# A change to a kernel

A Trainium2 kernel in Tile. Each change is traced through the code before it is run; then its result is given, and at the end why.

## The inputs

From the reference program:

~~~python
D_MODEL = 1024
BATCH = 1
SEQ = 1024
DEPTH = 2
GRID_W = 64
CTX_LEN = 256
N_EVEN = (DEPTH + 1) // 2
N_ODD = DEPTH // 2
D_FF = -(-8 * D_MODEL // (3 * 256)) * 256
RMS_EPS = 1e-6
FOURIER_CH = D_MODEL // 2
FOURIER_GROUPS = 4
FOURIER_GDIM = FOURIER_CH // FOURIER_GROUPS
HY_CH = D_MODEL - FOURIER_CH
HY_ORDER = 2
HY_SHORT = 3
HY_BANDS = 16
HY_EMB = 1 + 2 * HY_BANDS
HY_FILTER_HID = 64
HY_FAST_DECAY = 0.3
HY_SLOW_DECAY = 1.5
HY_DECAY_TARGET = 1e-2
AB_IN = FOURIER_CH + (HY_ORDER + 1) * HY_CH
NA_HEADS = 16
NA_HEAD_DIM = D_MODEL // NA_HEADS
NA_KH_MAX = 8
NA_KW = 16
NA_QCOLS = NA_KW
NA_KCOLS = 2 * NA_KW
kernel_name = "hybrid_fnet_hyena_natten_dit"
_drawn_inputs = setup_inputs
def setup_inputs(seed: int = 0) -> dict:
    key = jax.random.key(seed)
    ks = jax.random.split(key, 26)
    D = D_MODEL
    def nrm(k, shape, s):
        return jax.random.normal(k, shape, jnp.float32) * s
    return {
        "x": nrm(ks[0], (BATCH, SEQ, D), 1.0),
        "c": nrm(ks[1], (BATCH, D), 1.0),
        "ctx": nrm(ks[2], (BATCH, CTX_LEN, D), 1.0),
        "c_ctx": nrm(ks[3], (D,), 1.0),
        "ada_w": nrm(ks[4], (DEPTH, D, 6 * D), 0.5 * D ** -0.5),
        "ada_b": nrm(ks[5], (DEPTH, 6 * D), 0.02),
        "norm1_g": 1.0 + nrm(ks[6], (DEPTH, D), 0.02),
        "norm2_g": 1.0 + nrm(ks[7], (DEPTH, D), 0.02),
        "ffn_w_gate": nrm(ks[8], (DEPTH, D, D_FF), D ** -0.5),
        "ffn_w_up": nrm(ks[9], (DEPTH, D, D_FF), D ** -0.5),
        "ffn_w_down": nrm(ks[10], (DEPTH, D_FF, D), D_FF ** -0.5),
        "ab_w_in": nrm(ks[11], (N_EVEN, D, AB_IN), D ** -0.5),
        "ab_w_out": nrm(ks[12], (N_EVEN, FOURIER_CH + HY_CH, D), D ** -0.5),
        "hy_conv_w": nrm(ks[13], (N_EVEN, HY_SHORT, (HY_ORDER + 1) * HY_CH), HY_SHORT ** -0.5),
        "hy_conv_b": nrm(ks[14], (N_EVEN, (HY_ORDER + 1) * HY_CH), 0.02),
        "hy_f_w1": nrm(ks[15], (N_EVEN, HY_EMB, HY_FILTER_HID), HY_EMB ** -0.5),
        "hy_f_b1": nrm(ks[16], (N_EVEN, HY_FILTER_HID), 0.02),
        "hy_f_freq": 1.0 + nrm(ks[17], (N_EVEN, HY_FILTER_HID), 0.02),
        "hy_f_w2": nrm(ks[18], (N_EVEN, HY_FILTER_HID, HY_FILTER_HID), HY_FILTER_HID ** -0.5),
        "hy_f_b2": nrm(ks[19], (N_EVEN, HY_FILTER_HID), 0.02),
        "hy_f_w3": nrm(ks[20], (N_EVEN, HY_FILTER_HID, 2 * HY_ORDER * HY_CH), HY_FILTER_HID ** -0.5),
        "hy_bias": nrm(ks[21], (N_EVEN, HY_ORDER, HY_CH), 0.5),
        "na_w_qkv": nrm(ks[22], (N_ODD, D, 3 * D), D ** -0.5),
        "na_w_out": nrm(ks[23], (N_ODD, D, D), D ** -0.5),
        "na_rpb": nrm(ks[24], (N_ODD, NA_HEADS, 2 * NA_KH_MAX - 1, 2 * NA_KW - 1), 0.1),
        "final_g": 1.0 + nrm(ks[25], (D,), 0.02),
    }
def setup_inputs(seed=0):
    import zlib
    import numpy as np
    out = dict(_drawn_inputs(seed))
    spreads = {}
    factors = {'norm1_g': 8.0,
     'norm2_g': 6.653,
     'hy_conv_b': 8.0,
     'hy_f_w1': 3.333,
     'hy_f_b1': 8.0,
     'hy_f_freq': 8.0,
     'hy_f_w2': 2.947,
     'hy_f_b2': 8.0,
     'hy_f_w3': 3.165,
     'na_rpb': 8.0,
     'final_g': 2.813}
    for name, (base, spread) in spreads.items():
        noise = np.random.default_rng([zlib.crc32(name.encode()), seed]).standard_normal(out[name].shape)
        drawn = base * np.exp(spread * noise) if base else spread * noise
        out[name] = __import__('jax').numpy.asarray(drawn.astype(out[name].dtype))
    for name, factor in factors.items():
        out[name] = (out[name] * factor).astype(out[name].dtype)
    return out
~~~

## The kernel

This version passes the check below. Parts that the changes do not touch are left out, as marked.

~~~python
import math
from contextlib import ExitStack
import numpy as np
import concourse.bass as bass
import concourse.tile as tile
from concourse import mybir
from concourse.masks import make_identity
F32 = mybir.dt.float32
F32R = mybir.dt.float32r
F16 = mybir.dt.float16
AF = mybir.ActivationFunctionType
ALU = mybir.AluOpType
AX = mybir.AxisListType.X
MUL, ADD, SUB, MAX, MIN = ALU.mult, ALU.add, ALU.subtract, ALU.max, ALU.min
P = 128
D = 1024
KB = D // P
LAT = 1024
CTX = 256
NFB = 22
HC = 512
NEG = -1.0e30
EPS = 1e-6
PCS = (2, 0, 1)
# ... lines 25 to 32 stand in the diff
    u = _f32(x).view(np.uint32).astype(np.int64)
    return ((((u + 0x7FF + ((u >> 12) & 1)) >> 12) << 12).astype(np.uint32)).view(np.float32)
def _hilo(x64):
    h = _hi(_f32(x64))
    return h, _f32(x64 - h.astype(np.float64))
def _parts16(x64):
    h = x64.astype(np.float16)
    return h, (x64 - h.astype(np.float64)).astype(np.float16)
def _lin(a, b, n):
    f = np.float32
    st = (np.arange(n, dtype=f) * f(1.0 / (n - 1))).astype(f)
    r = (f(a) * (f(1) - st) + f(b) * st).astype(f)
    r[-1] = f(b)
    return r
def _blk(m):
    kk, n = m.shape
    return m.reshape(kk // P, P, n).transpose(1, 0, 2)
def hyena_consts(L):
    f = np.float32
    H = L // 2
    nb = H // P
# ... lines 54 to 56 left out
    z = np.concatenate([t01[:, None], np.cos(ang.astype(np.float64)).astype(f),
                        -np.sin(ang.astype(np.float64)).astype(f)], axis=1).astype(f)
# ... lines 59 to 61 left out
    lo = math.log(1e-2) / 1.5
    hi = math.log(1e-2) / 0.3
# ... lines 64 to 77 left out
    sc = np.ones((1, H))
    sc[0, 0] = 0.5
# ... lines 80 to 91 left out
        for j, part in enumerate(_parts16(m)):
# ... lines 93 to 95 left out
    return dict(za=z[ia].T, zb=z[ib].T, wa=wa, wb=wb, ff=fwd(ff, False), vf=fwd(vf, True), vi=inv)
def fourier_consts(L):
    H = L // 2
    nb = H // P
    sl = np.concatenate([np.arange(0, H, 2), np.arange(1, H, 2)])
# ... lines 101 to 104 left out
def make_consts():
# ... lines 106 to 115 left out
    _, c, s, _ = fourier_consts(LAT)
    fc = np.zeros((2, 4, 2, P, 512), np.float32)
    for i, m in enumerate((c, s)):
        for j, part in enumerate(_hilo(m)):
            fc[i, :, j] = part.reshape(4, P, 512)
    out["fc_l"] = fc
    _, c, s, _ = fourier_consts(CTX)
    fc = np.zeros((3, 2, P, 256), np.float32)
    for j in range(2):
        ch, sh = _hilo(c)[j], _hilo(s)[j]
# ... lines 126 to 130 left out
    for t, L in (("l", LAT), ("c", CTX)):
        g = np.concatenate([np.cos(cc), np.sin(cc)], axis=1) / math.sqrt(L * P)
        h, lo = _hilo(g)
        out["cg_" + t] = np.stack([h, lo])
# ... lines 135 to 145 left out
class Act:
    def __init__(self):
        self.t = {}
    def put(self, part, b, pc, ap):
        self.t[(part, b, pc)] = ap
    def ap(self, part, b, pc):
        if pc > 2:
            return self.t[(part, b, 1)][:, (pc - 3) * 256:(pc - 2) * 256]
        return self.t[(part, b, pc)]
class Builder:
    def __init__(self, ctx, tc, a, out, taps=None, stop=None):
        self.tc, self.nc, self.a, self.out = tc, tc.nc, a, out
        self.taps, self.stop = taps, stop
# ... lines 159 to 165 stand in the diff
        self.pp = ent(tc.tile_pool(name="pp", bufs=6, space=bass.MemoryType.PSUM))
        self.pq = ent(tc.tile_pool(name="pq", bufs=2, space=bass.MemoryType.PSUM))
        self.dr = ent(tc.tile_pool(name="dr", bufs=1, space=bass.MemoryType.DRAM))
        self.k = self.mk = self.pk = 0
        self.banks = 8
        self.sq = {}
    def nm(self, s):
        self.k += 1
        return f"{s}_{self.k}"
    def S4(self, dt=F32, w=1024):
# ... lines 176 to 181 stand in the diff
            return self.TK(dt, w)
        return self.pt.tile([P, w], dt, tag="t", name=self.nm("t"))
    def TK(self, dt=F32, w=512):
        return self.pko.tile([P, w], dt, tag="tk", name=self.nm("tk"))
    def PS(self):
        self.pk = (self.pk + 1) % self.banks
        return self.PQ() if self.pk >= 6 else self.pp.tile([P, 512], F32, tag="ps", name=self.nm("ps"))
    def PQ(self):
        return self.pq.tile([P, 512], F32, tag="pq", name=self.nm("pq"))
    def C(self, w, dt=F32, p=P):
        return self.cp.tile([p, w], dt, name=self.nm("c"), tag=self.nm("ct"))
    def DR(self, shape):
        return self.dr.tile(shape, F32, name=self.nm("d"), tag=self.nm("dt"))
    def ld(self, out, in_):
        self.nc.sync.dma_start(out, in_)
    def ldr(self, out, in_):
        self.nc.gpsimd.dma_start(out, in_)
    def tap(self, name, ap):
        if self.taps is not None and name in self.taps:
# ... lines 201 to 203 left out
    def mm(self, o, l, r, st, sp):
        self.nc.tensor.matmul(o, l, r, start=st, stop=sp)
    def split(self, src, hi, lo, pool=False):
        nc = self.nc
        self.last_hi = nc.scalar.copy(hi, src).ins
        eng = nc.gpsimd if pool else nc.vector
        eng.tensor_tensor(lo, src, hi.bitcast(F32), SUB)
    def weights(self, src, w=1024, cut=False, keep=None):
        st = self.pw.tile([P, 1024], F32, tag="ws", name=self.nm("ws"))
        if keep:
            hi, lo = keep
        else:
            hi = self.pw.tile([P, 1024], F32R, tag="wh", name=self.nm("wh"))
            lo = self.pw.tile([P, 1024], F32R, tag="wl", name=self.nm("wl"))
        self.ld(st.rearrange("p (n k) -> p n k", n=4) if cut else st[:, :w], src)
        self.split(st[:, :w], hi[:, :w], lo[:, :w])
        return hi, lo
    def mat(self, w, dt=F32R):
        self.mk ^= 1
        return self.pw.tile([P, w], dt, tag=("wh", "wl")[self.mk], name=self.nm("mat"))
    def cmat(self, w, src, view=None, small=False):
        if small:
            st, m = self.S2(F16), self.S2(F32R, w)
# ... lines 227 to 229 left out
        st = self.pw.tile([P, w], F16, tag="ws", name=self.nm("cs"))
# ... lines 231 to 234 left out
    def lin(self, wh, wl, off, ks, x, pcs, view=lambda x: x):
        acc = {pc: self.PS() for pc in pcs}
        n = len(ks)
        for i, kb in enumerate(ks):
            sl = slice(off + i * P, off + (i + 1) * P)
            for w, part in ((wh, 0), (wh, 1), (wl, 0)):
                for pc in pcs:
                    self.mm(acc[pc][:, :WID[pc]], w[:, sl], view(x.ap(part, kb, pc)),
                            i == 0 and w is wh and part == 0, i == n - 1 and w is wl)
        return acc
    def new_act(self, pcs=PCS, wide=True, blocks=range(KB)):
        act = Act()
        for pc in (0, 1):
            for b in blocks if pc in pcs else ():
                if wide:
                    t = self.S4(F32R)
                    act.put(0, b, pc, t[:, :512])
                    act.put(1, b, pc, t[:, 512:])
                else:
                    act.put(0, b, pc, self.S2(F32R))
                    act.put(1, b, pc, self.S2(F32R))
        if 2 in pcs:
            bl = list(blocks)
            for i in range(0, len(bl), 2):
                for part in (0, 1):
                    t = self.S2(F32R)
                    for j in range(2):
                        act.put(part, bl[i + j], 2, t[:, j * 256:(j + 1) * 256])
        return act
    def setup(self):
        nc, a = self.nc, self.a
        self.ident = self.C(P)
        make_identity(nc, self.ident)
        self.ones = self.C(P)
        nc.vector.memset(self.ones, 1.0)
        self.eps = self.C(1)
        nc.vector.memset(self.eps, EPS)
        self.mask = self.C(4)
        self.ld(self.mask, a["mask"])
        self.gs = self.C(40)
        self.ld(self.gs, a["gs"])
    def ada_begin(self):
        nc, a = self.nc, self.a
# ... lines 278 to 289 stand in the diff
        for nb in range(m * 8, m * 8 + 8):
            if where == "s2":
                st = [self.S2(), self.S2()]
                for j in (0, 1):
                    self.ld(st[j], a["ada_w"][l, nb, :, j * 512:(j + 1) * 512])
            else:
                t = self.mat(1024, F32) if where == "mat" else self.pw.tile([P, 1024], F32, tag="ws",
                                                                            name=self.nm("aw"))
                self.ld(t, a["ada_w"][l, nb])
                st = [t[:, :512], t[:, 512:]]
            for c in reversed(conds):
# ... lines 301 to 307 stand in the diff
        sl = slice(m * 8, m * 8 + 8)
        for c in conds:
            t = self.ada[(l, c)]
            nc.vector.tensor_tensor(t[:, sl], t[:, sl], self.adab[:, l * 48 + m * 8:l * 48 + m * 8 + 8], ADD)
            if m in (1, 4):
                g = (0 if m == 1 else 2) + l
                nc.vector.scalar_tensor_tensor(t[:, sl], t[:, sl], 1.0, self.gs[:, g * 8:g * 8 + 8], op0=ADD, op1=MUL)
    def ada_col(self, l, pc, m, b):
        return self.ada[(l, 1 if pc == 2 else 0)][:, m * 8 + b:m * 8 + b + 1]
    def square(self, x, b, pc):
        nc = self.nc
        w = WID[pc]
        t = self.TK()
        nc.scalar.activation(t[:, :w], x, AF.Square)
        if b == 0:
            self.sq[pc] = [t[:, :w]]
        else:
            acc = self.sq[pc][0]
            nc.vector.tensor_tensor(acc, acc, t[:, :w], ADD)
    def squares_pool(self, x, w):
        nc = self.nc
        for b in range(KB):
            nc.scalar.activation(x[b], x[b], AF.Square)
            if b % 4:
                nc.gpsimd.tensor_tensor(x[b & 4], x[b & 4], x[b], ADD)
        return [x[0][:, :w], x[4][:, :w]]
    def rms(self, pc):
        return self.rms_rest(self.sq.pop(pc), WID[pc], self.T())
# ... lines 336 to 339 left out
        ps = bank()
# ... lines 341 to 344 left out
        r = self.pt.tile([P, 4], F32, tag="rs", name=self.nm("rs"))
        nc.scalar.activation(r[:, :n], ps[:, :2 * n].rearrange("p (j t) -> p j t", t=2)[:, :, 0], AF.Sqrt,
                             scale=1.0 / D, bias=self.eps)
        self.recip = nc.vector.reciprocal(r[:, :n], r[:, :n]).ins
# ... lines 349 to 351 left out
        ps = bank()
# ... lines 353 to 355 left out
    def norm_block(self, x, b, pc, l, m, act, r):
        nc = self.nc
        w = WID[pc]
        sh, sc = self.ada_col(l, pc, m, b), self.ada_col(l, pc, m + 1, b)
        t = self.T()
        nc.vector.scalar_tensor_tensor(t[:, :w], x[b], sc, r[:, :w], op0=MUL, op1=MUL)
        hi, lo = act.ap(0, b, pc), act.ap(1, b, pc)
        nc.scalar.activation(hi, t[:, :w], AF.Identity, bias=sh)
        nc.vector.scalar_tensor_tensor(lo, t[:, :w], sh, hi.bitcast(F32), op0=ADD, op1=SUB)
    def norm(self, h, pcs, l, m, act):
        rs = [self.rms(pc) for pc in pcs]
        for pc, r in zip(pcs, rs):
            for b in range(KB):
                self.norm_block({b: h.ap(0, b, pc)}, b, pc, l, m, act, r)
# ... lines 370 to 398 left out
        for sq, c0, cw in (("l", 0, 512), ("c", 512, 128)):
# ... lines 400 to 415 left out
        nb = 4 if sq == "l" else 1
        w3, st = {}, []
# ... lines 418 to 456 left out
        nb = 4 if sq == "l" else 1
        acc = self.S2()
# ... lines 459 to 536 left out
        ps = self.PS()
# ... lines 538 to 551 left out
        for pc in (0, 1, 2):
# ... lines 553 to 569 left out
        for nb in order:
# ... lines 571 to 598 left out
    def hy_forward(self, sq, o):
        nc, a = self.nc, self.a
        PS, T = (self.PS, self.T) if sq == "l" else (self.PQ, self.T)
        nb = 4 if sq == "l" else 1
        H = nb * P
# ... lines 604 to 615 left out
        Y = self.Y[(sq, o)] = {}
# ... lines 617 to 654 left out
    def hy_inverse(self, sq, o, y):
        nc, a = self.nc, self.a
        PS, T = (self.PS, self.T) if sq == "l" else (self.PQ, self.T)
        nb = 4 if sq == "l" else 1
        H = nb * P
        hw = 256 if sq == "l" else 128
        Y = self.Y[(sq, o)]
# ... lines 662 to 734 left out
    def fourier(self, sq, y):
        nc, a = self.nc, self.a
        PS, T = (self.PS, self.T) if sq == "l" else (self.PQ, self.T)
        nb = 4 if sq == "l" else 1
        H, L = nb * P, 2 * nb * P
# ... lines 740 to 762 left out
        for g in range(4):
# ... lines 764 to 791 left out
            for src, off, nbk in ((prs[0], 0, nb), (prs[1], 128, nb), (prs[2], 0, 1)):
                dh, dl = self.S2(F32R, nbk * P), self.S2(F32R, nbk * P)
                for b0 in range(0, nbk, 2):
                    bs = range(b0, min(b0 + 2, nbk))
                    ps = PS()
                    for b in bs:
                        o = ps[:, (b - b0) * 256:(b - b0) * 256 + 256]
                        sl = slice(b * P, (b + 1) * P)
# ... lines 800 to 811 left out
            if sq == "l":
                ye, yo = PS(), PS()
                for b in range(4):
                    sl = slice(b * P, (b + 1) * P)
                    m = mats[(0, b)]
                    if b == 0:
                        for j, (xh, xl) in ((0, (ae[0][:, sl], ae[1][:, sl])), (1, am)):
                            c0 = slice(j * 256, j * 256 + 256)
# ... lines 820 to 842 left out
            raw = self.S4() if sq == "l" else self.S2()
# ... lines 844 to 853 left out
        if sq == "l":
            y.t.update(self.new_act(pcs=(0, 1), wide=True, blocks=range(0, 4)).t)
        nc.vector.tensor_tensor(q, q, qn, SUB)
        ps = PS()
        self.mm(ps[:, 0:4], cgf, q, True, True)
        nc.vector.tensor_copy(mid, ps[:, 0:4])
        for g in range(4):
            nc.vector.tensor_copy(raws[g][:, H:H + 1], mid[:, g:g + 1])
            for pc in ((0, 1) if sq == "l" else (2,)):
                src = raws[g][:, 512 * pc:512 * pc + 512] if sq == "l" else raws[g][:, :256]
                self.split(src, y.ap(0, g, pc), y.ap(1, g, pc))
    def out_proj(self, wname, y, groups, h, l, m, after):
        nc, a = self.nc, self.a
        todo = [nb for pcs in groups for nb in range(KB)]
        ready = []
        def fetch():
            if todo:
                ready.append(self.weights(a[wname][todo.pop(0)]))
        fetch()
        for pcs in groups:
            for nb in range(KB):
                wh, wl = ready.pop(0)
                fetch()
                acc = self.lin(wh, wl, 0, range(KB), y, pcs)
                for pc in pcs:
                    w = WID[pc]
                    t = h.ap(0, nb, pc)
# ... lines 881 to 969 stand in the diff
                    wh, wl = self.weights(a["wv"][ch, kp])
                    for tb in tbs:
                        pc, off = (2, (tb - 8) * P) if tb >= 8 else (tb // 4, (tb % 4) * P)
                        for j in (0, 1):
                            kb = 2 * kp + j
                            xh, xl = (u.ap(p, kb, pc)[:, off:off + P] for p in (0, 1))
                            h, lo = (w[:, j * 512:(j + 1) * 512] for w in (wh, wl))
                            self.mm(acc[tb], xh, h, kb == 0, False)
                            self.mm(acc[tb], xh, lo, False, False)
                            self.mm(acc[tb], xl, h, False, kb == KB - 1)
                for tb in tbs:
                    t = self.T()
                    nc.scalar.copy(t, acc[tb])
                    nc.vector.tensor_reduce(mx[:, ch * 10 + tb:ch * 10 + tb + 1], t, axis=AX, op=MAX,
                                            apply_absolute_value=True)
                    self.ld(self.vd[tb * P:(tb + 1) * P, ch * 512:(ch + 1) * 512], t)
        m1, m2 = self.C(1), self.C(1)
        self.vs, self.vsi = self.C(1), self.C(1)
        nc.vector.tensor_reduce(m1, mx, axis=AX, op=MAX)
# ... lines 989 to 991 left out
        nc.vector.tensor_scalar(self.vs, m1, 8192.0, None, op0=MUL)
        nc.vector.tensor_scalar(self.vsi, m2, 1.0 / 8192.0, None, op0=MUL)
    def attn_prep(self, pr, u):
# ... lines 995 to 998 left out
        def lin(wh, wl, pc, acc, view=lambda x: x):
            acc[pc] = self.PQ()
            for kb in range(KB):
                for w, part in ((wh, 0), (wh, 1), (wl, 0)):
                    self.mm(acc[pc][:, :WID[pc]], w[:, kb * P:(kb + 1) * P], view(u.ap(part, kb, pc)),
                            kb == 0 and w is wh and part == 0, kb == KB - 1 and w is wl)
                yield WID[pc] / 1024
        def by_chunk(x):
            return x.rearrange("p (r h c) -> p h r c", r=8, h=4)
        def value(c):
            st = self.T()
            w = 512 if c < 4 else 256
            if c < 4:
                src = self.vd[0:LAT].rearrange("(g r w) c -> r w g c", g=4, r=4)
# ... lines 1013 to 1024 left out
        acc = {}
        wk = self.aw
        for pc in (0, 1, 2):
# ... lines 1028 to 1040 left out
        for pc in (0, 1):
# ... lines 1042 to 1069 left out
        self.banks = 6
# ... lines 1071 to 1073 left out
        items, done = [], 0
# ... lines 1075 to 1088 left out
        self.banks = 8
        for _ in prep:
# ... lines 1091 to 1094 left out
        bias, loc = [], []
# ... lines 1096 to 1113 left out
        st = self.pt.tile([P, 16], F32, tag="st", name=self.nm("st"))
        cm, mx, nm, s1, s2, rv = (st[:, 2 * i:2 * i + 2] for i in range(6))
# ... lines 1116 to 1120 left out
        pc = self.T()
# ... lines 1122 to 1128 left out
        for src, n in ((pc, 4), (bias[0], 3), (bias[1], 3)):
# ... lines 1130 to 1168 left out
        ps = self.PS()
# ... lines 1170 to 1173 left out
        nc.vector.scalar_tensor_tensor(ol, ps, self.vsi, oh.bitcast(F32), op0=MUL, op1=SUB)
# ... lines 1175 to 1185 left out
        tiles = []
# ... lines 1187 to 1191 left out
    def run(self):
# ... lines 1193 to 1204 left out
        xs, rs = {}, {}
# ... lines 1206 to 1245 left out
        for i, _ in enumerate(fr):
# ... lines 1247 to 1254 left out
        for i, _ in enumerate(sp):
# ... lines 1256 to 1264 left out
        ada = (x for m in (2, 3, 4, 5) for x in self.ada_group(0, m, (0, 1), "s2"))
# ... lines 1266 to 1270 left out
        drain(ada)
        for _ in filt:
            pass
        self.banks = 6
        self.Y = {}
        y = Act()
        def ctx_chain():
# ... lines 1278 to 1283 left out
            yield from self.hy_inverse("c", 1, y)
        cc = ctx_chain()
        def every(g, n):
            for i, _ in enumerate(g):
                if i % n == n - 1:
                    next(cc, None)
# ... lines 1290 to 1292 left out
        y.t.update(self.new_act(pcs=(0, 1), wide=False, blocks=range(4, 8)).t)
        fl = self.fourier("l", y)
        for i, _ in enumerate(self.hy_inverse("l", 1, y)):
            if i % 2: next(cc, None)
            if i in (4, 12):
                next(fl)
        drain(cc)
        self.banks = 8
        drain(fl)
        self.banks = 6
        for b in range(8):
            self.tap(f"yl{b}", y.ap(0, b, 0))
            self.tap(f"yc{b}", y.ap(0, b, 2))
        h = Act()
        u = None
        def load_h(pcs):
            for pc in pcs:
# ... lines 1310 to 1322 stand in the diff
            self.tap(f"h1_{b}", h.ap(0, b, 0))
        u1 = Act()
        hd = [self.DR([P, LAT]) for _ in range(KB)]
        def after2(pcs):
            u1.t.update(self.new_act(pcs=pcs).t)
# ... lines 1328 to 1341 stand in the diff
                    t = self.S4(F32R)
                    o.put(part, b, 0, t[:, :512])
                    o.put(part, b, 1, t[:, 512:])
                for pc in pcs:
                    self.ld(o.ap(part, b, pc).bitcast(F32), self.od[b][part][:, pc * 512:pc * 512 + 512])
        def add_h(nb, pc, acc):
            t = h2.ap(0, nb, pc)
            nc.vector.scalar_tensor_tensor(t, acc, self.ada_col(1, pc, 2, nb), t, op0=MUL, op1=ADD)
        def load_h2(nb, pc):
            t = self.S2()
            self.ld(t, hd[nb][:, pc * 512:pc * 512 + 512])
            h2.put(0, nb, pc, t)
        def by_row(x):
            return x.rearrange("p (h r c) -> p r h c", r=8, h=4)
        def first_part(pc):
            for nb in range(KB):
                wh, wl = self.weights(a["w_out2"][nb, :, :768], 768)
                acc = self.PQ()
                for kb in range(6):
                    if pc == 0 and nb == 0:
                        load_o(kb, (0,))
                        yield 1
                    if pc == 0 and nb == 2:
                        load_o(kb, (1,))
                    if kb == 2:
                        load_h2(nb, pc)
                    for w, part in ((wh, 0), (wh, 1), (wl, 0)):
                        self.mm(acc, w[:, kb * P:(kb + 1) * P], by_row(o.ap(part, kb, pc)),
                                kb == 0 and w is wh and part == 0, kb == 5 and w is wl)
                    yield 0.5
                add_h(nb, pc, acc)
        self.attention(u1, first_part(0))
        for b in (6, 7):
            load_o(b, (0, 1))
        def last_part(pc):
            for i in (0, 1):
                wh, wl = self.weights(a["w_out2"][4 * i:4 * i + 4, :, 768:].rearrange("n p k -> p n k"), 1024, True)
                for j in range(4):
                    acc = self.lin(wh, wl, j * 256, (6, 7), o, (pc,), by_row)
# ... lines 1381 to 1393 stand in the diff
            for b0 in range(0, KB, n):
# ... lines 1395 to 1413 stand in the diff
    o["x_t"] = f["x"][0].T.reshape(KB, P, LAT)
    o["ctx_t"] = f["ctx"][0].T.reshape(4, 2, P, CTX).transpose(0, 2, 1, 3).reshape(4, P, 512)
    o["c"] = f["c"].reshape(1, D)
    o["c_ctx"] = f["c_ctx"].reshape(1, D)
    o["ada_w"] = f["ada_w"].transpose(0, 2, 1).reshape(2, 48, P, D)
    o["ada_b"] = f["ada_b"].reshape(96, P).T
    gs = np.concatenate([f["norm1_g"].reshape(16, P), f["norm2_g"].reshape(16, P), f["final_g"].reshape(8, P)])
    o["gs"] = gs.T
    def wblk(w):
        k, n = w.shape
        return w.reshape(k // P, P, n // P, P).transpose(2, 1, 0, 3).reshape(n // P, P, k)
    o["w_in"] = wblk(f["ab_w_in"][0])
    o["w_out"] = wblk(f["ab_w_out"][0])
# ... lines 1427 to 1437 stand in the diff
    o["wv"] = qkv[:, 2 * D:].reshape(4, 2, P, 2, 512).transpose(3, 0, 2, 1, 4).reshape(2, 4, P, 1024)
    w1, w2 = f["hy_f_w1"][0], f["hy_f_w2"][0]
    z1 = np.zeros((66, P), np.float32)
    z1[:33, :64], z1[33:, 64:] = w1, w1
    z2 = np.zeros((P, P), np.float32)
    z2[:64, :64], z2[64:, 64:] = w2, w2
    o["w1f"], o["w2f"] = z1, z2
    o["mlpv"] = np.stack([np.tile(f[k][0], 2) for k in ("hy_f_b1", "hy_f_b2", "hy_f_freq")], axis=1)
    o["w3"] = np.concatenate([f["hy_f_w3"][0]] * 2, axis=0)
    cw = np.concatenate([f["hy_conv_w"][0], f["hy_conv_b"]], axis=0)
    o["conv"] = cw.reshape(4, 12, P).transpose(2, 0, 1).reshape(P, 48)
    o["skip"] = f["hy_bias"][0].reshape(8, P).T
    rpb = f["na_rpb"][0]
    bias = np.full((16, 2, 4, P, 384), NEG, np.float32)
    for hf in range(2):
        for r in range(8):
            row = 8 * hf + r
            rs = min(max(row - 4, 0), 8)
            for c in range(4):
                for w in range(16):
                    qc = 16 * c + w
                    ws = min(max(qc - 8, 0), 48)
                    for kr in range(rs, rs + 8):
                        c0 = (kr - 4 * hf) * 32 + ws - KSTART[c]
                        dc = ws - qc + 15
                        bias[:, hf, c, r * 16 + w, c0:c0 + 16] = rpb[:, kr - row + 7, dc:dc + 16]
# ... lines 1464 to 1482 left out
~~~

## The check

Each version is built for the chip and then run in the instruction-level simulator with its race detector on. The run must end, and the outputs must be finite and agree with the reference within bounds. A version can fail by a data race, a semaphore race, a deadlock, NaN or inf, wrong values, a read of memory that it has not written, or a refusal by the build. The simulator fills memory that was never written with NaN and refuses most reads of bytes that still belong to an earlier tile. Tile gives a tile its slot at its first write; tiles of one tag take their slots in the order in which the code first writes them, while other ready work may be reordered; a deadlock over slots is found when the kernel is built.

## Change 1, to the kernel above

~~~diff
--- before.py
+++ after.py
@@ -25,8 +25,7 @@
 WID = {0: 512, 1: 512, 2: 256, 3: 256, 4: 256}
 OFF = {0: 0, 1: 512, 3: 512, 4: 768}
 KSTART = (0, 8, 24, 32)
-CHUNKS = ([[0]] + [[1 + 3 * i + j for j in range(3)] for i in range(7)],
-          [list(range(0, 6)), list(range(6, 12)), list(range(12, 18)), list(range(18, 22))])
+KCH = (range(0, 8), range(8, 16), range(16, 22))
 def _f32(a):
     return np.ascontiguousarray(a, dtype=np.float32)
 def _hi(x):
@@ -159,7 +158,8 @@
         ent = ctx.enter_context
         self.cp = ent(tc.tile_pool(name="cp", bufs=1))
         self.p4 = ent(tc.tile_pool(name="p4", bufs=20))
-        self.p2 = ent(tc.tile_pool(name="p2", bufs=39))
+        self.p2 = ent(tc.tile_pool(name="p2", bufs=35))
+        self.pg = ent(tc.tile_pool(name="pg", bufs=4))
         self.pt = ent(tc.tile_pool(name="pt", bufs=6))
         self.pko = ent(tc.tile_pool(name="pk", bufs=4))
         self.pw = ent(tc.tile_pool(name="pw", bufs=2))
@@ -176,6 +176,8 @@
         return self.p4.tile([P, w], dt, tag="s4", name=self.nm("s4"))
     def S2(self, dt=F32, w=512):
         return self.p2.tile([P, w], dt, tag="s2", name=self.nm("s2"))
+    def G(self, dt=F32, w=512):
+        return self.pg.tile([P, w], dt, tag="g", name=self.nm("g"))
     def T(self, dt=F32, w=512):
         self.tk = (getattr(self, "tk", 0) + 1) % 8
         if self.tk >= 6 and self.banks == 8 and not hasattr(self, "od"):
@@ -278,12 +280,14 @@
         self.ada = {(l, c): self.C(48) for l in (0, 1) for c in (0, 1)}
         self.adab = self.C(96)
         self.ld(self.adab, a["ada_b"])
-    def load_cond(self):
+    def load_cond(self, conds=(0, 1), wide=True):
         self.cond = []
-        for nme in ("c", "c_ctx"):
-            t = self.S4()
-            self.ld(t, self.a[nme].partition_broadcast(P))
-            self.nc.scalar.activation(t, t, AF.Silu)
+        for nme in [("c", "c_ctx")[i] for i in conds]:
+            t = self.S4() if wide else None
+            t = [t[:, :512], t[:, 512:]] if wide else [self.S2(), self.S2()]
+            for j, x in enumerate(t):
+                self.ld(x, self.a[nme][:, j * 512:(j + 1) * 512].partition_broadcast(P))
+                self.nc.scalar.activation(x, x, AF.Silu)
             self.cond.append(t)
     def ada_group(self, l, m, conds, where):
         nc, a = self.nc, self.a
@@ -301,7 +305,7 @@
                 half = self.pt.tile([P, 2], F32, tag="ah", name=self.nm("ah"))
                 for j in (0, 1):
                     o = st[j] if c == 0 else self.T()
-                    nc.vector.tensor_tensor_reduce(o, st[j], self.cond[c][:, j * 512:(j + 1) * 512], 1.0, 0.0, MUL, ADD,
+                    nc.vector.tensor_tensor_reduce(o, st[j], self.cond[c][j], 1.0, 0.0, MUL, ADD,
                                                    half[:, j:j + 1])
                 nc.vector.tensor_tensor(self.ada[(l, c)][:, nb:nb + 1], half[:, 0:1], half[:, 1:2], ADD)
             yield
@@ -881,89 +885,229 @@
                     nc.vector.scalar_tensor_tensor(t, acc[pc][:, :w], self.ada_col(l, pc, m, nb), t, op0=MUL, op1=ADD)
                     self.square(t, nb, pc)
             after(pcs)
-    def ffn(self, l, u, h, pcs, groups, after):
+    def pair(self, key, wide):
+        if wide:
+            t = self.S4(F32R)
+            t = (t[:, :512], t[:, 512:])
+        else:
+            t = (self.S2(F32R), self.S2(F32R))
+        self.X[key] = t
+        return t
+    def wino_first(self, h, l, m, r):
+        nc = self.nc
+        self.X, self.raw = {}, {}
+        for j in range(4):
+            for b in (j, j + 4):
+                t = self.S2()
+                sh, sc = self.ada_col(l, 0, m, b), self.ada_col(l, 0, m + 1, b)
+                nc.vector.scalar_tensor_tensor(t, h.ap(0, b, 0), sc, r, op0=MUL, op1=MUL)
+                hi, lo = self.pair(("B11" if b < 4 else "B21", j), False)
+                nc.scalar.activation(hi, t, AF.Identity, bias=sh)
+                nc.vector.scalar_tensor_tensor(lo, t, sh, hi.bitcast(F32), op0=ADD, op1=SUB)
+                self.raw[b] = t
+    def wino_second(self, h, l, m, r):
+        nc = self.nc
+        dsh = self.C(4)
+        ad = self.ada[(l, 0)]
+        nc.vector.tensor_tensor(dsh, ad[:, m * 8 + 4:m * 8 + 8], ad[:, m * 8:m * 8 + 4], SUB)
+        for j in range(4):
+            t12, t22 = self.T(), self.T()
+            for b, t in ((j, t12), (j + 4, t22)):
+                nc.vector.scalar_tensor_tensor(t, h.ap(0, b, 1), self.ada_col(l, 1, m + 1, b), r, op0=MUL, op1=MUL)
+            sh = self.ada_col(l, 1, m, j + 4)
+            t11, t21 = self.raw.pop(j), self.raw.pop(j + 4)
+            def out(key, src):
+                hi, lo = self.pair((key, j), True)
+                nc.scalar.copy(hi, src)
+                nc.vector.tensor_tensor(lo, src, hi.bitcast(F32), SUB)
+            nc.vector.tensor_tensor(t11, t12, t11, SUB)
+            t2 = self.T()
+            nc.vector.scalar_tensor_tensor(t2, t22, sh, t11, op0=ADD, op1=SUB)
+            out("T2", t2)
+            out("T1", t11)
+            nc.vector.scalar_tensor_tensor(t12, t22, dsh[:, j:j + 1], t12, op0=ADD, op1=SUB)
+            out("T3", t12)
+            nc.vector.scalar_tensor_tensor(t21, t21, sh, t2, op0=ADD, op1=SUB)
+            out("T4", t21)
+            hi, lo = self.pair(("B22", j), True)
+            nc.scalar.activation(hi, t22, AF.Identity, bias=sh)
+            nc.vector.scalar_tensor_tensor(lo, t22, sh, hi.bitcast(F32), op0=ADD, op1=SUB)
+    def wino_weights(self, src):
+        nc = self.nc
+        st = []
+        for x in src:
+            st.append(self.pw.tile([P, 1024], F32, tag="ws", name=self.nm("ws")))
+            self.ld(st[-1], x)
+        wh = self.pw.tile([P, 1024], F32R, tag="wh", name=self.nm("wh"))
+        wl = self.pw.tile([P, 1024], F32R, tag="wl", name=self.nm("wl"))
+        self.split(st[0], wh, wl)
+        a11, a12, a21, a22 = (t[:, c:c + 512] for t in st for c in (0, 512))
+        w = {"A11": (wh[:, :512], wl[:, :512]), "A12": (wh[:, 512:], wl[:, 512:])}
+        def op(key, x):
+            hi, lo = self.T(F32R) if key == "S4" else self.S2(F32R), self.S2(F32R)
+            self.split(x, hi, lo)
+            w[key] = (hi, lo)
+        s1, s2 = self.T(), self.T()
+        nc.vector.tensor_tensor(s1, a21, a22, ADD)
+        nc.vector.tensor_tensor(s2, s1, a11, SUB)
+        op("S2", s2)
+        op("S1", s1)
+        s3, s4 = self.T(), self.T()
+        nc.vector.tensor_tensor(s3, a11, a21, SUB)
+        op("S3", s3)
+        op("A22", a22)
+        nc.vector.tensor_tensor(s4, a12, s2, SUB)
+        op("S4", s4)
+        return w
+    def wino_steps(self, w, tile):
+        nc = self.nc
+        def prod(ps, a, b, first):
+            for j in range(4):
+                (wh, wl), (xh, xl) = w[a], self.X[(b, j)]
+                sl = slice(j * P, (j + 1) * P)
+                for x, y in ((wh, xh), (wh, xl), (wl, xh)):
+                    nc.tensor.matmul(ps, x[:, sl], y, start=first and j == 0 and x is wh and y is xh,
+                                     stop=j == 3 and x is wl, skip_group_check=True)
+        def snap(ps):
+            t = tile()
+            nc.scalar.copy(t, ps)
+            return t
+        pa = self.PS()
+        prod(pa, "A11", "B11", True)
+        c11 = snap(pa)
+        yield
+        pc = self.PS()
+        prod(pc, "A12", "B21", True)
+        nc.vector.tensor_tensor(c11, pc, c11, ADD)
+        yield
+        prod(pa, "S2", "T2", False)
+        c12 = snap(pa)
+        yield
+        pb = self.PS()
+        prod(pb, "S1", "T1", True)
+        yield
+        prod(pa, "S3", "T3", False)
+        c22 = snap(pa)
+        nc.vector.tensor_tensor(c22, pb, c22, ADD)
+        yield
+        prod(pa, "A22", "T4", False)
+        yield
+        prod(pb, "S4", "B22", False)
+        nc.vector.tensor_tensor(c12, pb, c12, ADD)
+        self.res = {(0, 0): c11, (0, 1): c12, (1, 1): c22, (1, 0): pa}
+        yield
+    def ffn(self, l, u, h, hs, groups, second, after):
         nc, a = self.nc, self.a
-        chunks = CHUNKS[l]
-        hid = {}
-        def gate_up(ci, fi, fb):
-            acts = Act()
-            if 2 in pcs:
-                t = self.S2(F32R)
-                acts.put(0, fb, 2, t[:, :256])
-                acts.put(1, fb, 2, t[:, 256:])
-            for part in (0, 1):
-                if fi == 0:
-                    t = self.S4(F32R)
-                    acts.put(part, fb, 0, t[:, :512])
-                    acts.put(part, fb, 1, t[:, 512:])
-                else:
-                    for pc in (0, 1):
-                        acts.put(part, fb, pc, self.S2(F32R))
-            gh, gl = self.weights(a["gate"][l, fb])
-            uh, ul = self.weights(a["up"][l, fb])
-            for grp in (((2, 0), (1,)) if l == 0 else ((0,), (1,))) if ci == 0 and fi == 0 else [pcs]:
-                ga = self.lin(gh, gl, 0, range(KB), u, grp)
-                ua = self.lin(uh, ul, 0, range(KB), u, grp)
-                for pc in grp:
+        hidd = [self.DR([P, 1280]) for _ in range(NFB)]
+        todo = iter(())
+        if u is not None:
+            self.load_cond()
+            todo = (x for m in (0, 1) for x in self.ada_group(1, m, (0, 1), "ws"))
+            for fb in range(NFB):
+                gh, gl = self.weights(a["gate"][l, fb])
+                uh, ul = self.weights(a["up"][l, fb])
+                ga = self.lin(gh, gl, 0, range(KB), u, (2,))[2]
+                ua = self.lin(uh, ul, 0, range(KB), u, (2,))[2]
+                t = self.T()
+                nc.scalar.activation(t[:, :256], ga[:, :256], AF.Silu)
+                nc.vector.tensor_tensor(t[:, :256], ua[:, :256], t[:, :256], MUL)
+                self.ldr(hidd[fb][:, 1024:], t[:, :256])
+                next(todo, None)
+        second()
+        def finish(i, gate):
+            up = self.res
+            for (r, c), g in gate.items():
+                x = up[(r, c)]
+                nc.vector.tensor_tensor(g, x, g, MUL)
+                self.ldr(hidd[2 * i + r][:, c * 512:(c + 1) * 512], g)
+        def take(g, n):
+            for _ in range(n):
+                next(g, None)
+        prev = None
+        for i in range(NFB // 2 + 1):
+            g = None
+            if i < NFB // 2:
+                wg = self.wino_weights([a["gate"][l, 2 * i], a["gate"][l, 2 * i + 1]])
+                g = self.wino_steps(wg, self.G)
+                take(g, 1)
+            if prev is not None:
+                take(prev[0], 2)
+                finish(i - 1, prev[1])
+            if g is None:
+                break
+            wu = self.wino_weights([a["up"][l, 2 * i], a["up"][l, 2 * i + 1]])
+            up = self.wino_steps(wu, self.TK)
+            take(g, 4)
+            take(up, 1)
+            take(g, 2)
+            gate = dict(self.res)
+            for k in ((0, 0), (1, 1), (0, 1)):
+                nc.scalar.activation(gate[k], gate[k], AF.Silu)
+            t = self.G()
+            nc.scalar.activation(t, gate[(1, 0)], AF.Silu)
+            gate[(1, 0)] = t
+            take(up, 4)
+            prev = (up, gate)
+        self.down(l, hidd, hs, h, groups, after)
+    def down(self, l, hidd, hs, h, groups, after):
+        nc, a = self.nc, self.a
+        for pcs in groups:
+            hid = Act()
+            todo = iter(())
+            if l == 0 and 0 in pcs:
+                self.load_cond((0,), False)
+                todo = (x for m in range(2, 6) for x in self.ada_group(1, m, (0,), "ws"))
+            for fb in range(NFB):
+                for pc in pcs:
                     w = WID[pc]
-                    t = self.T()
-                    nc.scalar.activation(t[:, :w], ga[pc][:, :w], AF.Silu)
-                    nc.vector.tensor_tensor(t[:, :w], ua[pc][:, :w], t[:, :w], MUL)
-                    self.split(t[:, :w], acts.ap(0, fb, pc), acts.ap(1, fb, pc))
-            hid.setdefault(ci, Act()).t.update(acts.t)
-        col = [0]
-        def down(ci, grps, after):
-            fbs = chunks[ci]
-            nk = len(fbs)
-            per = min(8, 8 // nk)
-            base = col[0]
-            kept = {}
-            for pcs_ in grps:
-                for n0 in range(0, KB, per):
-                    w = per * nk * P
-                    c0 = base + n0 * nk * P
-                    if n0 not in kept:
-                        keep = (self.S4(F32R), self.S4(F32R)) if after and l == 1 else None
-                        kept[n0] = self.weights(a["down"][l, :, c0:c0 + w], w, keep=keep)
-                    wh, wl = kept[n0] if after and l == 1 else kept.pop(n0)
-                    for j in range(per):
-                        nb = n0 + j
-                        acc = self.lin(wh, wl, j * nk * P, fbs, hid[ci], pcs_)
-                        for pc in pcs_:
-                            wd = WID[pc]
-                            t = h.ap(0, nb, pc)
-                            nc.vector.scalar_tensor_tensor(t, acc[pc][:, :wd], self.ada_col(l, pc, 5, nb), t,
-                                                           op0=MUL, op1=ADD)
-                            if after:
-                                self.square(t, nb, pc)
-                if after:
-                    after(pcs_)
-            col[0] += 8 * nk * P
-        if l == 0:
-            self.load_cond()
-        todo = iter(())
-        if l == 0:
-            todo = (x for m in range(6) for x in self.ada_group(1, m, (0, 1) if m < 2 else (0,), "ws"))
-        for ci, fbs in enumerate(chunks):
-            if ci == 1:
-                self.banks = 8
-            for fi, fb in enumerate(fbs):
-                if not (ci > 0 and fi == 0):
-                    gate_up(ci, fi, fb)
-                    if fi > 0:
-                        for _ in range(4):
-                            next(todo, None)
-            last = ci == len(chunks) - 1
-            if last:
-                self.banks = 6
-            if not last:
-                gate_up(ci + 1, 0, chunks[ci + 1][0])
-            down(ci, groups if last else [pcs], after if last else None)
+                    if pc == 2:
+                        t = self.S2(F32R)
+                        hi, lo = t[:, :256], t[:, 256:]
+                    elif fb < 20 if pc == 0 else fb >= (10 if l == 0 else 7):
+                        t = self.S4(F32R)
+                        hi, lo = t[:, :512], t[:, 512:]
+                    else:
+                        hi, lo = self.S2(F32R), self.S2(F32R)
+                    self.ld(lo.bitcast(F32), hidd[fb][:, pc * 512:pc * 512 + w])
+                    nc.scalar.copy(hi, lo.bitcast(F32))
+                    nc.vector.tensor_tensor(lo, lo.bitcast(F32), hi.bitcast(F32), SUB)
+                    hid.put(0, fb, pc, hi)
+                    hid.put(1, fb, pc, lo)
+            for nb in range(KB):
+                acc = {pc: self.PS() for pc in pcs}
+                for pc in pcs:
+                    if pc < 2 or nb % 2 == 0:
+                        t = self.S2()
+                        if pc < 2:
+                            self.ld(t, hs[nb][:, pc * 512:pc * 512 + 512])
+                            h.put(0, nb, pc, t)
+                        else:
+                            for k in (0, 1):
+                                self.ld(t[:, k * 256:k * 256 + 256], hs[nb + k][:, 1024:])
+                                h.put(0, nb + k, 2, t[:, k * 256:k * 256 + 256])
+                for ks in KCH:
+                    next(todo, None)
+                    w = len(ks) * P
+                    wh, wl = self.weights(a["down"][l, :, nb, ks[0] * P:ks[0] * P + w], w)
+                    for i, kb in enumerate(ks):
+                        sl = slice(i * P, (i + 1) * P)
+                        for x, part in ((wh, 0), (wh, 1), (wl, 0)):
+                            for pc in pcs:
+                                self.mm(acc[pc][:, :WID[pc]], x[:, sl], hid.ap(part, kb, pc),
+                                        kb == 0 and x is wh and part == 0, kb == NFB - 1 and x is wl)
+                for pc in pcs:
+                    w = WID[pc]
+                    t = h.ap(0, nb, pc)
+                    nc.vector.scalar_tensor_tensor(t, acc[pc][:, :w], self.ada_col(l, pc, 5, nb), t, op0=MUL, op1=ADD)
+                    self.square(t, nb, pc)
+            for _ in todo:
+                pass
+            after(pcs)
     def values(self, u):
         nc, a = self.nc, self.a
         self.vd = self.DR([10 * P, D])
         mx = self.C(20)
-        for tbs in ((8, 9, 0, 1, 2, 3), (4, 5, 6, 7)):
+        for tbs in ((0, 1, 2, 3), (4, 5, 6, 7, 8, 9)):
             for ch in range(2):
                 acc = {tb: self.PS() for tb in tbs}
                 for kp in range(4):
@@ -1310,13 +1454,24 @@
                 for b, t in enumerate(self.load_x(pc)):
                     h.put(0, b, pc, t)
         uf = Act()
-        def alloc_u(pcs):
-            uf.t.update(self.new_act(pcs=pcs).t)
+        hs0 = [self.DR([P, 1280]) for _ in range(KB)]
+        hs1 = [self.DR([P, 1280]) for _ in range(KB)]
+        def spill(h, hs, pcs):
+            for pc in pcs:
+                for b in range(KB):
+                    self.ldr(hs[b][:, pc * 512:pc * 512 + WID[pc]], h.ap(0, b, pc))
+        rest = []
         def after1(pcs):
-            alloc_u(pcs)
-            self.norm(h, pcs, 0, 3, uf)
+            spill(h, hs0, pcs)
             if 0 in pcs:
+                uf.t.update(self.new_act(pcs=(2,)).t)
+                rs = [self.rms(pc) for pc in pcs]
+                for b in range(KB):
+                    self.norm_block({b: h.ap(0, b, 2)}, b, 2, 0, 3, uf, rs[0])
                 load_h((1,))
+                self.wino_first(h, 0, 3, rs[1])
+            else:
+                rest.append(self.rms(1))
         load_h((2, 0))
         self.out_proj("w_out", y, [(2, 0), (1,)], h, 0, 2, after1)
         for b in range(8):
@@ -1328,14 +1483,15 @@
             for pc in pcs:
                 for b in range(KB):
                     if pc < 2:
-                        self.ld(hd[b][:, pc * 512:pc * 512 + 512], h.ap(0, b, pc))
-            self.norm(h, pcs, 1, 0, u1)
-        self.ffn(0, uf, h, PCS, [(2, 0), (1,)], after2)
+                        self.ld(hd[b][:, pc * 512:pc * 512 + 512], h3.ap(0, b, pc))
+            self.norm(h3, pcs, 1, 0, u1)
+        h3 = Act()
+        self.ffn(0, uf, h3, hs0, [(0,), (1,), (2,)], lambda: self.wino_second(h, 0, 3, rest.pop()), after2)
         for b in range(8):
             self.tap(f"h2_{b}", h.ap(0, b, 0))
         pass
         self.values(u1)
-        h2, o, u2 = Act(), Act(), Act()
+        h2, o, h4 = Act(), Act(), Act()
         def load_o(b, pcs):
             for part in (0, 1):
                 if 0 in pcs:
@@ -1381,13 +1537,12 @@
                     add_h(4 * i + j, pc, acc[pc])
                     self.square(h2.ap(0, 4 * i + j, pc), 4 * i + j, pc)
         last_part(0)
-        u2.t.update(self.new_act(pcs=(0, 1)).t)
-        self.norm(h2, (0,), 1, 3, u2)
+        spill(h2, hs1, (0,))
+        self.wino_first(h2, 1, 3, self.rms(0))
         for _ in first_part(1):
             pass
         last_part(1)
-        self.norm(h2, (1,), 1, 3, u2)
-        late = []
+        spill(h2, hs1, (1,))
         def scale_out(pc, r):
             w = WID[pc]
             n = 1024 // w
@@ -1395,19 +1550,14 @@
                 t = self.S4()
                 for j in range(n):
                     b = b0 + j
-                    nc.vector.scalar_tensor_tensor(t[:, j * w:(j + 1) * w], h2.ap(0, b, pc), self.gs[:, 32 + b:33 + b],
+                    nc.vector.scalar_tensor_tensor(t[:, j * w:(j + 1) * w], h4.ap(0, b, pc), self.gs[:, 32 + b:33 + b],
                                                    r[:, :w], op0=MUL, op1=MUL)
                 self.ld(self.out[b0:b0 + n, :, OFF[pc]:OFF[pc] + w].rearrange("b p t -> p b t"),
                         t.rearrange("p (b t) -> p b t", b=n))
         def after4(pcs):
-            late.append((pcs[0], self.rms(pcs[0])))
-            if pcs == (3,):
-                scale_out(*late.pop(0))
-            elif pcs == (4,):
-                with self.tc.issue_after(self.recip):
-                    scale_out(*late.pop(0))
-        self.ffn(1, u2, h2, (0, 1), [(0,), (3,), (4,)], after4)
-        scale_out(*late.pop(0))
+            scale_out(pcs[0], self.rms(pcs[0]))
+        r1 = self.rms(1)
+        self.ffn(1, None, h4, hs1, [(0,), (1,)], lambda: self.wino_second(h2, 1, 3, r1), after4)
 def host_layout(i):
     f = {k: np.asarray(v) for k, v in i.items()}
     o = {}
@@ -1427,11 +1577,8 @@
     o["w_out2"] = wblk(f["na_w_out"][0])
     o["gate"] = np.stack([wblk(f["ffn_w_gate"][l]) for l in range(2)])
     o["up"] = np.stack([wblk(f["ffn_w_up"][l]) for l in range(2)])
-    dn = []
-    for l in range(2):
-        w = f["ffn_w_down"][l].reshape(NFB, P, KB, P)
-        dn.append(np.concatenate([w[c].transpose(1, 2, 0, 3).reshape(P, -1) for c in CHUNKS[l]], axis=1))
-    o["down"] = np.stack(dn)
+    o["down"] = np.stack([w.reshape(NFB, P, KB, P).transpose(1, 2, 0, 3).reshape(P, KB, NFB * P)
+                          for w in f["ffn_w_down"]])
     qkv = f["na_w_qkv"][0]
     o["wq"] = wblk(qkv[:, :D])
     o["wk"] = wblk(qkv[:, D:2 * D])
~~~

### Trace

1. The hunks in order.
- Constants: `CHUNKS` goes, `KCH` comes.
- Pools: `p2` 39 to 35; new `pg`, 4 bufs, tag "g", with helper `G`.
- `load_cond` stores two 512-wide halves per condition; `ada_group` reads `self.cond[c][j]`.
- `ffn` is replaced by `pair`, `wino_first`, `wino_second`, `wino_weights`, `wino_steps`, a new `ffn`, and `down` (tags s4, s2, t, tk, g, ws/wh/wl, ps; DRAM `hidd`).
- `values`: context blocks move to the second group of `tbs`.
- `run`: `hs0`/`hs1` spills, `rest`, `h3`, `h4`, changed `after1`, `after2`, `after4`.
- `host_layout`: `down` becomes [2, P, KB, NFB*P].

2. Pool space. 39 S2 slots of 2 KiB become 35 + 4 of the same size, so the sum is unchanged except for two `self.C(4)` tiles. Growth is tiny.

3. `load_cond`. `a["c"]` is (1, D); the slice `[:, j*512:(j+1)*512]` keeps rank 2, and the broadcast goes to a [P,512] target. The consumer printed in the diff uses `self.cond[c][j]`. In `down` only condition 0 is loaded and `ada_group(1, m, (0,), "ws")` indexes only 0. Any other reader of `self.cond` would be in left-out lines.

4. Does the seven-product algebra hold? `wblk` puts k-blocks 0-3 of output block 2i in columns 0:512 of the first tile, so A11, A12, A21, A22 unpack correctly. S1=A21+A22, S2=S1-A11, S3=A11-A21, S4=A12-S2 match the code. On the right, raw tiles lack the shift. T1 = `t12 - t11`, where the shift cancels. T2 = t22 + sh(j+4) - T1, which is B22-T1. T3 = t22 + dsh - t12 with dsh = sh(j+4)-sh(j), which is B22-B12. T4 = t21 + sh(j+4) - T2 = B21-T2, the negative of the usual term. Then pa = P1, P1+S2T2, +S3T3, +A22T4, and the last is C21 with the sign absorbed. c12 = (P1+P6)+(P5+S4B22); c22 = (P1+P6+P7)+P5; c11 = P1+P2. All four are right.

5. Do the open accumulators survive being read? `start=first and j == 0 and x is wh and y is xh` is true for one matmul per tile. Later products use start False. The Trainium skill's PSUM page says a stop flag has no effect and that a matmul without the first flag adds where the bit is set; ScalarE and VectorE do not alter bits. Each tile is a whole bank of 512 fp32, so no other group's start clears it. The mid-group `snap(pa)` is ordered by Tile's dependencies. Each vector op has at most one PSUM input (`pc` with `c11`, `pb` with `c22`, `pa` with `g`), which is legal.

6. Generator bookkeeping. There are seven yields. g: 1, then 4, then 2, total 7; `gate = dict(self.res)` follows directly. up: 1, then 4, then 2 in the next trip, after which `finish` reads `self.res`, set by that seventh step. Trip 0 has prev None; trip 10 does fb 20 and 21; trip 11 has g None, finishes i=10 and breaks. `hidd[2*i+r]` covers 0..21.

7. G slots: three snaps plus `t` make four, all held until `finish`. The next trip's `take(g, 1)` wants a fifth before `finish` in code order. Is that a cycle? That snap waits for a slot; `finish` needs prev's products A22·T4 and S4·B22, a vector add, vector multiplies and gpsimd DMAs. Their operands are already loaded, and pa of the new g has its own bank. None needs the blocked snap, so a slot comes free. TK: three of four for up, and the next up's first snap comes after `finish`.

8. S2 in the trip: X keeps B11 and B21, 16 tiles. Each `wino_weights` takes 4·2+1 = 9. New wg beside prev up: 16+18 = 34 of 35. wu comes after prev's last product in code order, again 34. wh/wl: two of each, with g's released before the wg after next.
T: s2, s3, s4 and S4's hi, plus the other set's S4 hi, total 5 of 6. s1 dies at `op("S1")`. `T` does not divert to TK, since banks is 6 in layer 0 and `od` exists in layer 1.

9. S4: five wide pairs times four j is exactly 20. In layer 0 the two cond tiles end with the 17th `next(todo)`, before 22 trips are done, and y's wide tiles end with `out_proj`. In layer 1 the o tiles end with `last_part(1)`. Nothing else holds S4 through the products. In `down`, 20 S4 for pc 0; then u1's 8 plus 12 (fb 10..21) is 20; layer 1 has 4 from `scale_out` plus 15.
S2 in `down`: pc 1 of layer 0 has 20 + 8; pc 2 has 22 + 4, with u1's 8 making 34.

10. S2 around `after1`. If `load_x` (left out) uses S2, y's 24 plus h's 12 is 36 of 35; the last h tile waits for y, which is released by matmuls that need PSUM only, so it moves. Next, uf 8, h pc 1 8, and 24 of `wino_first` make 40. The last ones wait until uf dies in the context loop. That loop uses ws/wh/wl, T, PSUM and S4, no S2; T has r for pc 0 and pc 1 held and four free. y's pc 1 tiles go with group 1, whose h was loaded before `wino_first`. No cycle follows, provided other ready work passes the blocked tiles, which Tile allows.

11. PSUM rotation. Layer 0, banks 6: order g.pa, g.pc, g.pb, up.pa, up.pc, up.pb. Only pa and pb of each set live long; six suffice. Layer 1 with banks 8 sends two of eight to `pq`, and each is free long before its next turn. `values` takes 4, 4, 6, 6 of six.

12. `down` data. Host layout [P, KB, NFB*P] matches `a["down"][l, :, nb, ks[0]*P:...]`; widths 1024, 1024, 768. Start at kb 0, stop at 21. Who writes `hs` and `hidd` before the read? `spill` writes pc 0 and 2 in the first `after1`, pc 1 in the second; the context loop writes `hidd[:, 1024:]`, `finish` the rest. Layer 1 reads only columns 0..1023, written by both spills. Even nb loads pc 2 for nb and nb+1. `lo` is loaded, copied to hi, then overwritten by the rounded difference.

13. Modulation: layer 1 m 0,1 are made for both conditions in the context loop, ahead of `after2`; m 2..5 for condition 0 in the pc 0 pass, ahead of attention's output step.

14. Left open: the filter, Hyena, Fourier and attention stages also draw S2, now 35, and their lines are mostly left out. A slot cycle there cannot be shown or excluded.

15. Weighing: no fault was found in algebra, flags, indices or printed slot counts. The riskiest new access is the G tile that `snap` requests ahead of `finish`; it is closed by `take(prev[0], 2)` and `finish` needing nothing from it. The forecast is a pass, with a slot deadlock in unseen stages the main alternative.

Verdict before the run: it passes the check (chance of passing: 75 in 100).

### Result

The version passed the check.

## Why change 1 passed

A near version deadlocked:

~~~text
DeadlockException: Deadlock detected!
Tile s4_2456_10384 (needed by I-10385, InstTensorCopy from kernel.py::917) is waiting for a slot of tag 's4' of pool 'p4' (bufs=20); all of that tag's slots are held by s4_2033_8290, s4_2035_8295, s4_2037_8300, s4_2039_8305, s4_2041_8310, s4_2043_8315, s4_2045_8320, s4_2047_8325, s4_2150_8656, s4_2439_10333, s4_2440_10336, s4_2441_10340, s4_2442_10344, s4_2443_10347, s4_2447_10357, s4_2448_10360, s4_2449_10364, s4_2450_10368, s4_2451_10371, s4_2455_10381.
[cut]
~~~

From that version to this one (the hunks that bear on the fault; 9 others are left out):

~~~diff
--- before.py
+++ after.py
@@ -278,10 +281,12 @@
         self.adab = self.C(96)
         self.ld(self.adab, a["ada_b"])
-    def load_cond(self):
+    def load_cond(self, conds=(0, 1), wide=True):
         self.cond = []
-        for nme in ("c", "c_ctx"):
-            t = self.S4()
-            self.ld(t, self.a[nme].partition_broadcast(P))
-            self.nc.scalar.activation(t, t, AF.Silu)
+        for nme in [("c", "c_ctx")[i] for i in conds]:
+            t = self.S4() if wide else None
+            t = [t[:, :512], t[:, 512:]] if wide else [self.S2(), self.S2()]
+            for j, x in enumerate(t):
+                self.ld(x, self.a[nme][:, j * 512:(j + 1) * 512].partition_broadcast(P))
+                self.nc.scalar.activation(x, x, AF.Silu)
             self.cond.append(t)
     def ada_group(self, l, m, conds, where):
@@ -881,16 +886,15 @@
                     self.square(t, nb, pc)
             after(pcs)
-    def pair(self, key):
-        if self.npair < 20:
+    def pair(self, key, wide):
+        if wide:
             t = self.S4(F32R)
             t = (t[:, :512], t[:, 512:])
         else:
             t = (self.S2(F32R), self.S2(F32R))
-        self.npair += 1
         self.X[key] = t
         return t
     def wino_first(self, h, l, m, r):
         nc = self.nc
-        self.X, self.npair, self.raw = {}, 0, {}
+        self.X, self.raw = {}, {}
         for j in range(4):
             for b in (j, j + 4):
@@ -898,5 +902,5 @@
                 sh, sc = self.ada_col(l, 0, m, b), self.ada_col(l, 0, m + 1, b)
                 nc.vector.scalar_tensor_tensor(t, h.ap(0, b, 0), sc, r, op0=MUL, op1=MUL)
-                hi, lo = self.pair(("B11" if b < 4 else "B21", j))
+                hi, lo = self.pair(("B11" if b < 4 else "B21", j), False)
                 nc.scalar.activation(hi, t, AF.Identity, bias=sh)
                 nc.vector.scalar_tensor_tensor(lo, t, sh, hi.bitcast(F32), op0=ADD, op1=SUB)
@@ -914,5 +918,5 @@
             t11, t21 = self.raw.pop(j), self.raw.pop(j + 4)
             def out(key, src):
-                hi, lo = self.pair((key, j))
+                hi, lo = self.pair((key, j), True)
                 nc.scalar.copy(hi, src)
                 nc.vector.tensor_tensor(lo, src, hi.bitcast(F32), SUB)
@@ -926,5 +930,5 @@
             nc.vector.scalar_tensor_tensor(t21, t21, sh, t2, op0=ADD, op1=SUB)
             out("T4", t21)
-            hi, lo = self.pair(("B22", j))
+            hi, lo = self.pair(("B22", j), True)
             nc.scalar.activation(hi, t22, AF.Identity, bias=sh)
             nc.vector.scalar_tensor_tensor(lo, t22, sh, hi.bitcast(F32), op0=ADD, op1=SUB)
@@ -999,5 +1003,5 @@
         if u is not None:
             self.load_cond()
-            todo = (x for m in range(6) for x in self.ada_group(1, m, (0, 1) if m < 2 else (0,), "ws"))
+            todo = (x for m in (0, 1) for x in self.ada_group(1, m, (0, 1), "ws"))
             for fb in range(NFB):
                 gh, gl = self.weights(a["gate"][l, fb])
@@ -1009,6 +1013,5 @@
                 nc.vector.tensor_tensor(t[:, :256], ua[:, :256], t[:, :256], MUL)
                 self.ldr(hidd[fb][:, 1024:], t[:, :256])
-                if fb >= 4:
-                    next(todo, None)
+                next(todo, None)
         second()
         def finish(i, gate):
@@ -1041,12 +1044,9 @@
             for k in ((0, 0), (1, 1), (0, 1)):
                 nc.scalar.activation(gate[k], gate[k], AF.Silu)
-            t = self.S2()
+            t = self.G()
             nc.scalar.activation(t, gate[(1, 0)], AF.Silu)
             gate[(1, 0)] = t
             take(up, 4)
             prev = (up, gate)
-            take(todo, 4)
-        for _ in todo:
-            pass
         self.down(l, hidd, hs, h, groups, after)
     def down(self, l, hidd, hs, h, groups, after):
@@ -1054,4 +1054,8 @@
         for pcs in groups:
             hid = Act()
+            todo = iter(())
+            if l == 0 and 0 in pcs:
+                self.load_cond((0,), False)
+                todo = (x for m in range(2, 6) for x in self.ada_group(1, m, (0,), "ws"))
             for fb in range(NFB):
                 for pc in pcs:
@@ -1083,4 +1087,5 @@
                                 h.put(0, nb + k, 2, t[:, k * 256:k * 256 + 256])
                 for ks in KCH:
+                    next(todo, None)
                     w = len(ks) * P
                     wh, wl = self.weights(a["down"][l, :, nb, ks[0] * P:ks[0] * P + w], w)
@@ -1096,4 +1101,6 @@
                     nc.vector.scalar_tensor_tensor(t, acc[pc][:, :w], self.ada_col(l, pc, 5, nb), t, op0=MUL, op1=ADD)
                     self.square(t, nb, pc)
+            for _ in todo:
+                pass
             after(pcs)
     def values(self, u):
~~~

The tightest place is `wino_second`. It writes five wide pairs for each of four j, which is all 20 slots of `s4`, and the products keep them. Any other live `s4` tile there leaves a pair without a slot.

The line that keeps it right is `todo = (x for m in (0, 1) for x in self.ada_group(1, m, (0, 1), "ws"))`, with one `next(todo, None)` in each of 22 context trips. The 16 column blocks are traced before `second()`, so both wide condition tiles have had their last reader. The later groups run in `down` on S2 halves from `self.load_cond((0,), False)`.

The near version drew its generator from `range(6)` and went on with `take(todo, 4)` inside the product loop. Its `pair` put the first 20 pairs in `s4`: eight from `wino_first` and twelve from `wino_second`. The message lists eight early holders, the lone `s4_2150_8656` (likely the condition tile) and eleven late ones. `s4_2456_10384`, the twelfth late pair, waits in `I-10385`. The lone tile's last readers come trips later, behind weights whose operand tiles need slots in `p2`, and there the operand tiles of S1 and S4 stay held: S1·T1 needs the missing pair, and S4·B22 follows it in `pb` (`wh`/`wl` hold only A11 and A12, which meet B11 and B21).

The deciding rule, that at least one holder of a full tag must be releasable without the blocked write, comes from the message and the code.

The trace in hindsight. The forecast was right. Step 9 decided it: "five wide pairs times four j is exactly 20", with the condition tiles finished before `second()`.

Step 9 is false in one count: "the two cond tiles end with the 17th `next(todo)`". Two groups of eight blocks put the last read in the 16th call; the 17th only adds the bias and scale.

Step 15 put the G tile first among the risks; the near run broke at the S4 count of step 9 instead. The G order of step 7 recounts correctly.

Step 10 rested on a guess about `load_x`, and step 14 on left-out stages. The result settles both doubts for the build: 35 S2 slots sufficed. It says nothing about a chip, not run.

To carry over. When a change makes long-lived tiles fill a tag's slots exactly, find every other tile of that tag and check that its last reader is traced before them, above all a reader inside a generator advanced step by step.
